# A change to a kernel

A Trainium2 kernel in Tile. Each change is traced through the code before it is run; then its result is given, and at the end why.

## The inputs

From the reference program:

~~~python
D_MODEL = 2048
BATCH = 1
SEQ = 512
DEPTH = 1
DEC_BATCH = 8
DEC_SEQ = 1
PAST_LEN = 4096
PAGE_SIZE = 128
MIX_DIM = D_MODEL
CONV_DIM = MIX_DIM // 2
CONV_GROUPS = 16
CONV_WIDTH = 3
GLA_HEADS = 4
GLA_V_DIM = MIX_DIM - CONV_DIM
GLA_QK_DIM = GLA_V_DIM // 2
GLA_DK = GLA_QK_DIM // GLA_HEADS
GLA_DV = GLA_V_DIM // GLA_HEADS
GATE_RANK = 16
GATE_TAU = 16.0
GLA_CHUNK = 64
D_FF = 5632
EPS = 1e-6
_S1 = CONV_DIM
_S2 = _S1 + CONV_DIM
_S3 = _S2 + CONV_DIM
_S4 = _S3 + GLA_QK_DIM
_S5 = _S4 + GLA_QK_DIM
_S6 = _S5 + GLA_V_DIM
_S7 = _S6 + GLA_V_DIM
IN_COLS = _S7 + GATE_RANK
kernel_name = "hybrid_shortconv_gla_convffn_step"
_drawn_inputs = setup_inputs
def setup_inputs(seed: int = 0) -> dict:
    key = jax.random.key(seed)
    ks = jax.random.split(key, 20)
    nrm = jax.random.normal
    f32 = jnp.float32
    return {
        "x_prompt": nrm(ks[0], (BATCH, SEQ, D_MODEL), f32),
        "x_sample": nrm(ks[1], (DEC_BATCH, DEC_SEQ, D_MODEL), f32),
        "state_conv": nrm(ks[2], (DEPTH, DEC_BATCH, CONV_WIDTH - 1, CONV_DIM), f32),
        "state_gla": 0.5 * nrm(ks[3], (DEPTH, DEC_BATCH, GLA_HEADS, GLA_DK, GLA_DV), f32),
        "state_ffn_conv": nrm(ks[4], (DEPTH, DEC_BATCH, CONV_WIDTH - 1, D_FF), f32),
        "norm_mix_g": 1.0 + 0.02 * nrm(ks[5], (DEPTH, D_MODEL), f32),
        "w_in": nrm(ks[6], (DEPTH, D_MODEL, IN_COLS), f32) * D_MODEL ** -0.5,
        "conv_w": nrm(ks[7], (DEPTH, CONV_WIDTH, CONV_DIM), f32) * CONV_WIDTH ** -0.5,
        "gate_w2": nrm(ks[8], (DEPTH, GATE_RANK, GLA_QK_DIM), f32) * GATE_RANK ** -0.5,
        "gate_b": 0.1 * nrm(ks[9], (DEPTH, GLA_QK_DIM), f32),
        "gla_norm_g": 1.0 + 0.02 * nrm(ks[10], (DEPTH, GLA_V_DIM), f32),
        "w_out": nrm(ks[11], (DEPTH, MIX_DIM, D_MODEL), f32) * MIX_DIM ** -0.5,
        "norm_ffn_g": 1.0 + 0.02 * nrm(ks[12], (DEPTH, D_MODEL), f32),
        "w_up": nrm(ks[13], (DEPTH, D_MODEL, 2 * D_FF), f32) * D_MODEL ** -0.5,
        "ffn_conv_w": nrm(ks[14], (DEPTH, CONV_WIDTH, D_FF), f32) * CONV_WIDTH ** -0.5,
        "ffn_conv_b": 0.02 * nrm(ks[15], (DEPTH, D_FF), f32),
        "w_down": nrm(ks[16], (DEPTH, D_FF, D_MODEL), f32) * D_FF ** -0.5,
        "final_norm_g": 1.0 + 0.02 * nrm(ks[17], (D_MODEL,), f32),
    }
def setup_inputs(seed=0):
    import zlib
    import numpy as np
    out = dict(_drawn_inputs(seed))
    spreads = {}
    factors = {'gla_norm_g': 8.0, 'norm_ffn_g': 2.92, 'ffn_conv_b': 6.702, 'final_norm_g': 2.827}
    for name, (base, spread) in spreads.items():
        noise = np.random.default_rng([zlib.crc32(name.encode()), seed]).standard_normal(out[name].shape)
        drawn = base * np.exp(spread * noise) if base else spread * noise
        out[name] = __import__('jax').numpy.asarray(drawn.astype(out[name].dtype))
    for name, factor in factors.items():
        out[name] = (out[name] * factor).astype(out[name].dtype)
    return out
~~~

## The kernel

This version passes the check below. Parts that the changes do not touch are left out, as marked.

~~~python
from collections import deque
from contextlib import ExitStack
import concourse.bass as bass
import concourse.tile as tile
from concourse import mybir
from concourse.masks import make_identity
from concourse._compat import with_exitstack
F32 = mybir.dt.float32
F32R = mybir.dt.float32r
U8 = mybir.dt.uint8
AF = mybir.ActivationFunctionType
ALU = mybir.AluOpType
PSUM = bass.MemoryType.PSUM
DRAM = bass.MemoryType.DRAM
P = 128
D = 2048
KD = D // P
NP = 512
NS = 8
T = NP + NS
HT = T // 2
NH = 4
DV = 256
RANK = 16
FF = 5632
NF = FF // P
CH = 4
EPS = 1e-6
QSCALE = 128 ** -0.5
TAU = 16.0
@with_exitstack
def trunk_kernel(
    ctx: ExitStack, tc: tile.TileContext,
    x_prompt, x_sample, state_conv, state_gla, state_ffn_conv, norm_mix_g, w_in, conv_w,
    gate_w2, gate_b, gla_norm_g, w_out, norm_ffn_g, w_up, ffn_conv_w, ffn_conv_b, w_down,
    final_norm_g,
    y_prompt, y_sample, new_conv_p, new_gla_p, new_ffn_p, new_conv_s, new_gla_s, new_ffn_s,
):
    nc = tc.nc
    x_prompt = x_prompt[0]
    x_sample = x_sample[:, 0, :]
    w_in, w_out, w_up, w_down = w_in[0], w_out[0], w_up[0], w_down[0]
    cp = ctx.enter_context(tc.tile_pool(name="consts", bufs=1))
    wp = ctx.enter_context(tc.tile_pool(name="weights", bufs=3))
    tp = ctx.enter_context(tc.tile_pool(name="tmp", bufs=8))
    dp = ctx.enter_context(tc.tile_pool(name="scratch", bufs=1, space=DRAM))
    mmp = ctx.enter_context(tc.tile_pool(name="mm", bufs=2, space=PSUM))
    def tmp():
        return tp.tile([P, T + 2], F32, tag="t", name="t")
    def two(ap):
        return ap.rearrange("p (a b) -> p a b", a=2)
    def load(w, k0, nk, c0, ncol):
        raw = wp.tile([P, 1024], F32, tag="raw", name="raw")[:, : nk * ncol]
        nc.sync.dma_start(
            raw.rearrange("p (k c) -> p k c", k=nk),
            w[k0 * P : (k0 + nk) * P, c0 : c0 + ncol].rearrange("(k p) c -> p k c", p=P),
        )
        return raw, nk
    def parts(raw, nk):
        n = raw.shape[1]
        hi = wp.tile([P, 1024], F32R, tag="hi", name="hi")[:, :n]
        lo = wp.tile([P, 1024], F32R, tag="lo", name="lo")[:, :n]
        nc.scalar.activation(hi, raw, AF.Copy)
        nc.vector.tensor_tensor(lo, raw, hi.bitcast(F32), op=ALU.subtract)
        return (
            hi.rearrange("p (k c) -> p k c", k=nk),
            lo.rearrange("p (k c) -> p k c", k=nk),
        )
    def piece(*where):
        return parts(*load(*where))
    def split(src, hi, lo, scale=None):
        if scale is None:
            nc.scalar.activation(hi, src, AF.Copy)
            nc.vector.tensor_tensor(lo, src, hi.bitcast(F32), op=ALU.subtract)
        else:
            nc.scalar.activation(hi, src, AF.Copy, scale=scale)
            nc.vector.scalar_tensor_tensor(
                lo, src, scale, hi.bitcast(F32), op0=ALU.mult, op1=ALU.subtract
            )
    HALVES = [(0, HT), (HT, HT)]
    def mm3(ps, lhs, acts, first, last, halves=HALVES):
        wh, wl = lhs
        xh, xl = acts
        for i, (w, x) in enumerate(((wh, xh), (wh, xl), (wl, xh))):
            for b, (t0, n) in enumerate(halves):
                nc.tensor.matmul(
                    ps[:, b, :n], w, x[:, t0 : t0 + n],
                    start=first and i == 0, stop=last and i == 2,
                )
    soon, queue = deque(), deque()
    def tick():
        if soon:
            soon.popleft()()
            return
        while queue:
            try:
                next(queue[0])
                return
            except StopIteration:
                queue.popleft()
    def drain():
        while soon or queue:
            tick()
    def new_mm():
        return mmp.tile([P, 2, 512], F32, tag="mm", name="mm")
    def span(ps, w, acts, k0, pk0, nk, nkt):
        for k in range(k0, k0 + nk):
            mm3(ps, (w[0][:, k - pk0, :], w[1][:, k - pk0, :]), acts[k], k == 0, k == nkt - 1)
    def group(w, c0, acts):
        ps = new_mm()
        ws = [piece(w, k0, 8, c0, P) for k0 in (0, 8)]
        for k0 in range(0, KD, 4):
            span(ps, ws[k0 // 8], acts, k0, k0 // 8 * 8, 4, KD)
            tick()
        return ps
    idn = cp.tile([P, P], F32, name="idn")
    make_identity(nc, idn)
    ones = cp.tile([P, P], F32, name="ones")
    nc.vector.memset(ones, 1.0)
    eps_t = cp.tile([P, 1], F32, name="eps_t")
    nc.vector.memset(eps_t, EPS)
    actx = ctx.enter_context(ExitStack())
    bigA = actx.enter_context(tc.tile_pool(name="bigA", bufs=1, side="right"))
    xa = [
        (
            bigA.tile([P, T], F32R, tag=f"xh{k}", name=f"xh{k}"),
            bigA.tile([P, T], F32R, tag=f"xl{k}", name=f"xl{k}"),
        )
        for k in range(KD)
    ]
    xT_d = dp.tile([KD, P, T], F32, name="xT_d")
    x1_d = dp.tile([KD, P, T], F32, name="x1_d")
    o_d = dp.tile([NH * 2, P, T], F32, name="o_d")
    v_d = dp.tile([NH, NS, DV], F32, name="v_d")
    par = cp.tile([P, 68], F32, name="par")
    parf = cp.tile([P, 176], F32, name="parf")
    stc = cp.tile([P, 8, 16], F32, name="stc")
    stf = cp.tile([P, NF, 16], F32, name="stf")
    R = cp.tile([P, T], F32, name="R")
    glr = cp.tile([32, T], F32, name="glr")
    gmix, gffn, gb, gng, cw = (
        par[:, 0:16], par[:, 16:32], par[:, 32:36], par[:, 36:44], par[:, 44:68]
    )
    fcw, fcb = parf[:, 0 : 3 * NF], parf[:, 3 * NF : 4 * NF]
    def ptt(out, a, b, op):
        nc.gpsimd.tensor_tensor(out, a, b, op=op)
    def newton(r, v, t, eng):
        eng.tensor_tensor(t, r, r, op=ALU.mult)
        eng.tensor_tensor(t, t, v, op=ALU.mult)
        eng.tensor_scalar(t, t, -0.5, 1.5, op0=ALU.mult, op1=ALU.add)
        eng.tensor_tensor(r, r, t, op=ALU.mult)
    def rsqrt(src, n, v, r, t, eng):
        nc.scalar.activation(v, src, AF.Identity, scale=1.0 / n, bias=eps_t)
        nc.scalar.activation(r, v, AF.Ln)
        nc.scalar.activation(r, r, AF.Exp, scale=-0.5)
        newton(r, v, t, eng)
    LEVELS = [64, 32, 16, 8, 4, 2, 1]
    masks = {}
    idn8 = cp.tile([P, P], U8, name="idn8")
    def make_masks(mkp):
        nc.vector.tensor_copy(idn8, idn)
        for s in LEVELS:
            mf = mkp.tile([P, P], F32, tag="mf", name="mf", bufs=2)
            nb = P // (2 * s)
            nc.gpsimd.memset(mf, 1.0)
            m3 = mf.rearrange("p (n h s) -> p n h s", n=nb, h=2)
            nc.gpsimd.memset(m3[:, :, 0, :], 0.0)
            nc.gpsimd.affine_select(
                out=m3[:, :, 1, :], in_=m3[:, :, 1, :], compare_op=ALU.is_ge, fill=0.0,
                base=0, pattern=[[-2 * s, nb], [0, s]], channel_multiplier=1,
            )
            nc.gpsimd.affine_select(
                out=m3[:, :, 1, :], in_=m3[:, :, 1, :], compare_op=ALU.is_ge, fill=0.0,
                base=s - 1, pattern=[[2 * s, nb], [0, s]], channel_multiplier=-1,
            )
            masks[s] = cp.tile([P, P], U8, name=f"mask{s}")
            nc.vector.tensor_copy(masks[s], mf)
    with ExitStack() as es:
        sp = es.enter_context(tc.tile_pool(name="start", bufs=1))
        tpp = es.enter_context(tc.tile_pool(name="startps", bufs=2, space=PSUM))
        def tps():
            return tpp.tile([P, 1024], F32, tag="tp", name="tp")
        wg = sp.tile([P, KD, P], F32R, name="wg")
        nc.gpsimd.memset(wg.bitcast(F32), 0.0)
        def low_rank_weights():
            raw = sp.tile([P, KD, RANK], F32, name="wgraw")
            nc.sync.dma_start(raw, w_in[:, 6144:6160].rearrange("(k p) c -> p k c", p=P))
            nc.scalar.activation(wg[:, :, 0:16], raw, AF.Copy)
            nc.vector.tensor_tensor(
                wg[:, :, 16:32], raw, wg[:, :, 0:16].bitcast(F32), op=ALU.subtract
            )
        def low_rank_gate(ps, k0, nk):
            for k in range(k0, k0 + nk):
                for j in range(2):
                    for b in range(2):
                        nc.tensor.matmul(
                            ps[:, b, :HT], wg[:, k, :], xa[k][j][:, b * HT : (b + 1) * HT],
                            start=k == 0 and j == 0, stop=k == KD - 1 and j == 1,
                        )
        prow = sp.tile([68, P], F32, name="prow")
        xs = sp.tile([NS, D], F32, name="xs")
        xc = [[sp.tile([P, 4, P], F32, name=f"x0{j}") for j in range(4)]]
        xc += [sp.tile([P, 4, 512], F32, name=f"xc{c}") for c in range(1, 4)]
        def load_x(dst, f0):
            n = dst.shape[2]
            nc.sync.dma_start(dst, x_prompt[:, f0 : f0 + n].rearrange("(t p) f -> p t f", p=P))
        def x_part(k, t):
            c, j = k // 4, k % 4
            return xc[0][j][:, t, :] if c == 0 else xc[c][:, t, j * P : (j + 1) * P]
        cols = (3584, 3072)
        nc.scalar.dma_start(prow[0:16, :], norm_mix_g[0].rearrange("(k p) -> k p", p=P))
# ... lines 212 to 224 left out
        first = [new_mm() for _ in cols]
        for _ in range(8):
            nc.tensor.matmul(first[0][:, 0, :P], ones, ones, start=True, stop=True)
        part = sp.tile([P, 4, 7], F32, name="part")
        parts_s = sp.tile([NS, 4], F32, name="parts_s")
        var = sp.tile([P, 5], F32, name="var")
        nc.vector.memset(var, float(D))
        gm = sp.tile([P, 16], F32, name="gm")
        ps = tps()
        nc.tensor.transpose(ps[:, :16], prow[:16, :], idn[:16, :16])
        nc.vector.tensor_copy(gm, ps[:, :16])
        def x_tile(k):
            ps = tps()
            for t in range(4):
                nc.tensor.transpose(ps[:, t * P : (t + 1) * P], x_part(k, t), idn)
            nc.tensor.transpose(ps[:, NP:T], xs[:, k * P : (k + 1) * P], idn[:NS, :NS])
            split(ps[:, :T], xa[k][0], xa[k][1], gm[:, k : k + 1])
            st = tmp()
            nc.vector.tensor_copy(st[:, :T], ps[:, :T])
            nc.sync.dma_start(xT_d[k], st[:, :T])
        srow = sp.tile([P, P], F32, name="srow")
        frow = sp.tile([64, 11 * P], F32, name="frow")
        prow2 = sp.tile([P, P], F32, name="prow2")
        prow3 = sp.tile([P, P], F32, name="prow3")
        def load_rows():
            for g in range(8):
                nc.sync.dma_start(
                    srow[16 * g : 16 * (g + 1), :],
                    state_conv[0].rearrange("b r c -> (b r) c")[:, g * P : (g + 1) * P],
# ... lines 254 to 265 left out
        def param_columns():
            ps = tps()
            nc.tensor.transpose(ps[:, :68], prow, idn[:68, :68])
            nc.tensor.transpose(ps[:, 128:256], srow, idn)
            nc.tensor.transpose(ps[:, 512:600], prow2[:88, :], idn[:88, :88])
            nc.tensor.transpose(ps[:, 600:688], prow3[:88, :], idn[:88, :88])
            nc.vector.tensor_copy(par, ps[:, :68])
            nc.vector.tensor_copy(stc.rearrange("p a b -> p (a b)"), ps[:, 128:256])
            nc.vector.tensor_copy(parf, ps[:, 512:688])
        def state_columns():
            ps = tps()
            for j in range(11):
                nc.tensor.transpose(
                    ps[:, j * 64 : (j + 1) * 64], frow[:, j * P : (j + 1) * P], idn[:64, :64]
                )
            for g in range(4):
                nc.vector.tensor_copy(
                    stf[:, g * 11 : (g + 1) * 11, :],
                    ps[:, : 11 * 64].rearrange("p (j g r) -> p j g r", j=11, g=4)[:, :, g, :],
                )
# ... lines 286 to 320 left out
        rs, tn, vv = (sp.tile([P, 5], F32, name=f"rs{i}") for i in range(3))
# ... lines 322 to 325 left out
        ps = tps()
        for t in range(4):
            nc.tensor.matmul(
                ps[:, t * P : (t + 1) * P], rs[:, t : t + 1].to_broadcast([P, P]), idn,
                start=True, stop=True,
            )
        nc.tensor.matmul(
            ps[:, NP:T], rs[:NS, 4:5].to_broadcast([NS, P]), idn[:NS, :NS],
            start=True, stop=True,
        )
        nc.vector.tensor_copy(R, ps[:, :T])
        low_rank_gate(glr_ps, 12, 4)
        nc.vector.tensor_tensor(two(glr), glr_ps[:32, :, :HT], two(R[:32, :]), op=ALU.mult)
        make_masks(sp)
    msp = ctx.enter_context(tc.tile_pool(name="misc", bufs=4, space=PSUM))
    def bank():
        return msp.tile([P, 512], F32, tag="ms", name="ms")
    def evac(ps, out, r=R):
        nc.vector.tensor_tensor(two(out), ps[:, :, :HT], two(r), op=ALU.mult)
    def conv(z, w, taps, j, st):
        c = tmp()
        tap = lambda i: w[:, i * taps + j : i * taps + j + 1]
        nc.vector.tensor_scalar(c[:, :T], z[:, 2:], tap(2), None, op0=ALU.mult)
        for i in (1, 0):
            nc.vector.scalar_tensor_tensor(
                c[:, :NP], z[:, i : i + NP], tap(i), c[:, :NP], op0=ALU.mult, op1=ALU.add
            )
            nc.vector.scalar_tensor_tensor(
                c[:, NP:T], st[:, i::2], tap(i), c[:, NP:T], op0=ALU.mult, op1=ALU.add
            )
        return c
    def rsqrt_wide(src, n, out):
        v, t = tmp(), tmp()
        for b in range(2):
            ps = bank()
            u = slice(b * HT, (b + 1) * HT)
            nc.tensor.matmul(ps[:, :HT], ones, src[:, u], start=True, stop=True)
            nc.scalar.activation(v[:, u], ps[:, :HT], AF.Identity, scale=1.0 / n, bias=eps_t)
        v, t = v[:, :T], t[:, :T]
        nc.scalar.activation(out, v, AF.Ln)
        nc.scalar.activation(out, out, AF.Exp, scale=-0.5)
        newton(out, v, t, nc.gpsimd)
    zp = ctx.enter_context(tc.tile_pool(name="zpads", bufs=1))
    zpad = [zp.tile([P, T + 2], F32, name=f"zpad{i}") for i in range(2)]
    for z in zpad:
        nc.vector.memset(z[:, 0:2], 0.0)
    zcount = [0]
    last = [None]
    def next_z():
        zcount[0] += 1
        return zpad[zcount[0] % 2]
    def keep_last(z, j, n, new_p, new_s):
        jj = j % n
        if jj == 0:
            last[0] = zp.tile([P, 10, n], F32, tag=f"last{n}", name="last", bufs=2)
        nc.gpsimd.tensor_copy(last[0][:, :, jj], z[:, NP:])
        if jj == n - 1:
            lt, c0 = last[0], (j - n + 1) * P
            def out():
                ps = bank()
                nc.tensor.transpose(
                    ps[: 10 * n, :P], lt.rearrange("p r j -> p (r j)"), idn
                )
                flat = zp.tile([110, P], F32, tag="flat", name="flat", bufs=2)
                nc.scalar.activation(flat[: 10 * n, :], ps[: 10 * n, :P], AF.Copy)
                for r in range(10):
                    dst = new_p[0, 0, r] if r < 2 else new_s[0, r - 2, 1]
                    nc.sync.dma_start(
                        dst[c0 : c0 + n * P].rearrange("(j p) -> j p", p=P),
                        flat[r * n : (r + 1) * n, :],
                    )
            soon.append(lambda: None)
            soon.append(out)
    with ExitStack() as mix:
        ya_p = mix.enter_context(tc.tile_pool(name="ya", bufs=1))
        ym = [
            (
                ya_p.tile([P, T], F32R, tag=f"yh{k}", name=f"yh{k}"),
                ya_p.tile([P, T], F32R, tag=f"yl{k}", name=f"yl{k}"),
            )
            for k in range(4)
        ]
        def conv_tile(j):
            ps = group(w_in, 1024 + j * P, xa)
            cgr = tmp()
            evac(ps, cgr[:, :T])
            ps = group(w_in, 2048 + j * P, xa)
            hr = tmp()
            evac(ps, hr[:, :T])
            z = next_z()
            ptt(z[:, 2:], cgr[:, :T], hr[:, :T], ALU.mult)
            keep_last(z, j, 8, new_conv_p, new_conv_s)
            c = conv(z, cw, 8, j, stc[:, j, :])
            ps = group(w_in, j * P, xa)
            bgr, ya = tmp(), tmp()
            evac(ps, bgr[:, :T])
            nc.vector.tensor_tensor(ya[:, :T], bgr[:, :T], c[:, :T], op=ALU.mult)
            split(ya[:, :T], ym[j][0], ym[j][1])
        with ExitStack() as gl:
            gp = gl.enter_context(tc.tile_pool(name="gla", bufs=1))
            at = gp.tile([P, 4, P], F32, name="at")
            nc.gpsimd.memset(at, 0.0)
            qm = gp.tile([P, NS, 32], F32, name="qm")
            nc.gpsimd.memset(qm, 0.0)
            sel = gp.tile([P, NS], F32, name="sel")
# ... lines 431 to 436 left out
            w2s = gp.tile([32, 512], F32, name="w2s")
            for i in range(2):
                nc.sync.dma_start(w2s[16 * i : 16 * (i + 1), :], gate_w2[0])
            done = [0]
            def v_rows(v, vt, d, c0, n):
                pb = bank()
                for c in range(c0, c0 + n):
                    nc.tensor.transpose(
                        pb[:, (c - c0) * P : (c - c0 + 1) * P], v[:, c * P : (c + 1) * P], idn
                    )
                nc.scalar.activation(
                    vt[:, c0 : c0 + n, d * P : (d + 1) * P],
                    pb[:, : n * P].rearrange("p (c k) -> p c k", c=n), AF.Copy,
                )
            def v_samples(v, h):
                ps = bank()
                for d in range(2):
                    nc.tensor.transpose(ps[:NS, d * P : (d + 1) * P], v[d][:, NP:T], idn)
                vss = gp.tile([NS, DV], F32, tag="vss", name="vss")
                nc.scalar.activation(vss, ps[:NS, :DV], AF.Copy)
                nc.sync.dma_start(v_d[h], vss)
            def gla_head(h, q, k, vt):
# ... lines 459 to 474 left out
                bc = gp.tile([P, 4, P], F32, tag="bc", name="bc")
# ... lines 476 to 480 left out
                asm = gp.tile([P, NS], F32, tag="asm", name="asm", bufs=2)
# ... lines 482 to 488 left out
                def level(s):
# ... lines 490 to 493 left out
                    e = gp.tile([P, NP], F32, tag="e", name="e", bufs=2)
                    L = gp.tile([P, NP], F32, tag="L", name="L", bufs=2)
# ... lines 496 to 505 left out
                    return L
                def scores(lhs, rhs, mask):
                    pb = bank()
                    for c in range(4):
                        nc.tensor.matmul(
                            pb[:, c * P : (c + 1) * P], lhs[:, c, :], rhs[:, c, :],
                            start=True, stop=True,
                        )
                    nc.vector.copy_predicated(
                        at, mask[:, None, :].to_broadcast([P, 4, P]),
                        pb.rearrange("p (c i) -> p c i", c=4),
                    )
                def sample_pair(b0):
                    s0 = gp.tile([P, 2, DV], F32, tag="s0", name="s0", bufs=2)
# ... lines 520 to 522 left out
                    vb = gp.tile([P, 2, DV], F32, tag="vb", name="vb", bufs=2)
# ... lines 524 to 537 left out
                def sample_out(b0, s0):
                    for i in range(2):
                        b = b0 + i
                        j = b % 4
                        nc.tensor.matmul(
                            pos[32 * j : 32 * (j + 1), :DV], qm[:, b, :], s0[:, i, :],
                            start=b < 4, stop=b >= 4, tile_position=(0, 32 * j),
                        )
# ... lines 546 to 553 left out
                for i, s in enumerate(LEVELS):
                    L = Ls[i].rearrange("p (c i) -> p c i", c=4)
# ... lines 556 to 562 left out
                    if i == len(LEVELS) - 3:
                        qb = gp.tile([P, 4, P], F32, tag="qb", name="qb")
                        nc.scalar.activation(qb, bc, AF.Exp, scale=1.0 / TAU)
                        ec = gp.tile([P, 4], F32, tag="ec", name="ec")
                        nc.gpsimd.tensor_copy(ec, qb[:, :, P - 1])
                        kc = gp.tile([P, 4, P], F32, tag="e", name="kc", bufs=2)
# ... lines 569 to 574 left out
                    if i == 6:
                        os_ = gp.tile([P, DV], F32, tag="os", name="os")
                        nc.scalar.activation(os_, pos[:, :DV], AF.Copy)
                    yield
                o = gp.tile([P, 2, T], F32, tag="o", name="o")
# ... lines 580 to 582 left out
                kt = gp.tile([P, 4, P], F32, tag="L", name="kt", bufs=2)
# ... lines 584 to 594 left out
                S = gp.tile([P, DV], F32, tag="S", name="S")
# ... lines 596 to 637 left out
            for h in range(NH):
                ps = group(w_in, 3584 + h * P, xa) if h else first[0]
                k = gp.tile([P, T], F32, tag="qk", name="k", bufs=5)
# ... lines 641 to 643 left out
                q = gp.tile([P, T], F32, tag="qk", name="q", bufs=5)
# ... lines 645 to 647 left out
                vt = gp.tile([P, 4, DV], F32, tag="vt", name="vt", bufs=2)
                v = []
                for d in range(2):
                    ps = group(w_in, 4096 + h * DV + d * P, xa)
                    t = gp.tile([P, T], F32, tag="v", name="v", bufs=2)
                    evac(ps, t)
                    v.append(t)
                    soon.append(lambda t=t, vt=vt, d=d: v_rows(t, vt, d, 0, 4))
                soon.append(lambda v=v, h=h: v_samples(v, h))
                queue.append(gla_head(h, q, k, vt))
                if h:
                    conv_tile(h - 1)
            conv_tile(NH - 1)
            assert not queue, len(queue)
        yb_p = mix.enter_context(tc.tile_pool(name="yb", bufs=1))
        ym += [
            (
                yb_p.tile([P, T], F32R, tag=f"yh{k}", name=f"yh{k}"),
                yb_p.tile([P, T], F32R, tag=f"yl{k}", name=f"yl{k}"),
            )
            for k in range(4, 8)
        ]
        for j in range(4, 8):
            conv_tile(j)
        for j in range(8):
            og, e, on = tmp(), tmp(), tmp()
            nc.sync.dma_start(on[:, :T], o_d[j])
            ps = group(w_in, 5120 + j * P, xa)
            evac(ps, og[:, :T])
            nc.scalar.activation(e[:, :T], og[:, :T], AF.Silu)
            nc.vector.tensor_tensor(e[:, :T], e[:, :T], on[:, :T], op=ALU.mult)
            y = (
                yb_p.tile([P, T], F32R, tag=f"ybh{j}", name=f"ybh{j}"),
                yb_p.tile([P, T], F32R, tag=f"ybl{j}", name=f"ybl{j}"),
            )
            split(e[:, :T], y[0], y[1])
            ym.append(y)
        ssq = cp.tile([P, T], F32, name="ssq")
        for m in range(KD):
            xt = tmp()
            nc.sync.dma_start(xt[:, :T], xT_d[m])
            ps = group(w_out, m * P, ym)
            nc.vector.tensor_tensor(
                two(xt[:, :T]), ps[:, :, :HT], two(xt[:, :T]), op=ALU.add
            )
            nc.gpsimd.dma_start(x1_d[m], xt[:, :T])
            split(xt[:, :T], xa[m][0], xa[m][1], gffn[:, m : m + 1])
            if m == 0:
                nc.scalar.activation(ssq, xt[:, :T], AF.Square)
            else:
                sq = tmp()
                nc.scalar.activation(sq[:, :T], xt[:, :T], AF.Square)
                ptt(ssq, ssq, sq[:, :T], ALU.add)
    ap_ = ctx.enter_context(tc.tile_pool(name="acc", bufs=1))
    hp_ = ctx.enter_context(tc.tile_pool(name="h", bufs=2 * CH))
    acc = [ap_.tile([P, T], F32, name=f"acc{m}") for m in range(KD)]
    soon.append(lambda: None)
    soon.append(lambda: rsqrt_wide(ssq, D, R))
    for dst, src in ((new_conv_s, state_conv), (new_ffn_s, state_ffn_conv)):
        nc.gpsimd.dma_start(dst[0, :, 0, :], src[0, :, 1, :])
    def up(t):
        ps = group(w_up, t * P, xa)
        u = next_z()
        evac(ps, u[:, 2:])
        keep_last(u, t, 11, new_ffn_p, new_ffn_s)
        c = conv(u, fcw, NF, t, stf[:, t, :])
        s = tmp()
        nc.scalar.activation(s[:, :T], c[:, :T], AF.Silu, bias=fcb[:, t : t + 1])
        ptt(s[:, :T], s[:, :T], R, ALU.mult)
        ps = group(w_up, FF + t * P, xa)
        hv = tmp()
        nc.vector.tensor_tensor(two(hv[:, :T]), ps[:, :, :HT], two(s[:, :T]), op=ALU.mult)
        hh = hp_.tile([P, T], F32R, tag="hh", name="hh")
        hl = hp_.tile([P, T], F32R, tag="hl", name="hl")
        split(hv[:, :T], hh, hl)
        return hh, hl
    NCH = NF // CH
    def down(c, hs):
        for m2 in range(0, KD, 2):
            wh, wl = piece(w_down, c * CH, CH, m2 * P, 2 * P)
            for m in (m2, m2 + 1):
                ps = new_mm()
                co = (m - m2) * P
                for i in range(CH):
                    mm3(
                        ps, (wh[:, i, co : co + P], wl[:, i, co : co + P]), hs[i],
                        i == 0, i == CH - 1,
                    )
                if c == 0:
                    x1 = tmp()
                    nc.sync.dma_start(x1[:, :T], x1_d[m])
                    prev = x1[:, :T]
                else:
                    prev = acc[m]
                nc.vector.tensor_tensor(two(acc[m]), ps[:, :, :HT], two(prev), op=ALU.add)
    nxt = []
    for c in range(NCH - 1):
        hs = nxt + [up(c * CH + i) for i in range(len(nxt), CH)]
        ahead = CH if c == NCH - 2 else 1
        nxt = [up((c + 1) * CH + i) for i in range(ahead)]
        down(c, hs)
    hs = nxt
    drain()
    actx.close()
    fp = ctx.enter_context(tc.tile_pool(name="fin", bufs=1, side="right"))
    gf = fp.tile([P, D], F32, name="gf")
    nc.gpsimd.dma_start(gf, final_norm_g.partition_broadcast(P))
    def half(t0, tiles):
        n = sum(x[1] for x in tiles)
        fin = fp.tile([P, 3, D], F32, tag="y", name="y", bufs=2)
        sums = fp.tile([P, 3, 4], F32, tag="sums", name="sums", bufs=2)
        nc.vector.memset(sums, 1.0)
        pt = [None]
        def rows(m):
            if m % 4 == 0:
                pt[0] = [bank() for _ in tiles]
            for i, (u0, un) in enumerate(tiles):
                nc.tensor.transpose(
                    pt[0][i][:un, (m % 4) * P : (m % 4 + 1) * P], acc[m][:, u0 : u0 + un], idn
                )
            if m % 4 == 3:
                b = m // 4
                for i, (u0, un) in enumerate(tiles):
                    junk = tmp()
                    nc.scalar.activation(
                        junk[:un, :512], pt[0][i][:un, :], AF.Square,
                        accum_out=sums[:un, i, b : b + 1],
                    )
                    f = fin[:un, i, b * 512 : (b + 1) * 512]
                    nc.vector.tensor_tensor(
                        f, pt[0][i][:un, :], gf[:un, b * 512 : (b + 1) * 512], op=ALU.mult
                    )
        for m2 in range(0, KD, 2):
            wh, wl = piece(w_down, (NCH - 1) * CH, CH, m2 * P, 2 * P)
            for m in (m2, m2 + 1):
                ps = new_mm()
                co = (m - m2) * P
                for i in range(CH):
                    mm3(
                        ps, (wh[:, i, co : co + P], wl[:, i, co : co + P]), hs[i],
                        i == 0, i == CH - 1, [(t0, n)],
                    )
                    if i == 1:
                        tick()
                a = acc[m][:, t0 : t0 + n]
                nc.vector.tensor_tensor(a, ps[:, 0, :n], a, op=ALU.add)
                if m:
                    rows(m - 1)
        def finish():
            rows(KD - 1)
            var, vv, rs, tn = (
                fp.tile([P, 3], F32, tag=f"fin{i}", name="fin", bufs=2) for i in range(4)
            )
            nc.vector.reduce_sum(var, sums, axis=mybir.AxisListType.X)
            rsqrt(var, D, vv, rs, tn, nc.vector)
            for b in range(4):
# ... lines 804 to 815 left out
_INS = [
# ... lines 817 to 820 left out
_OUTS = [
# ... lines 822 to 824 left out
def kernel(**inputs):
# ... lines 826 to 832 left out
    for name in _INS:
        a = _np.ascontiguousarray(inputs[name])
        arrays[f"in_{name}_dram"] = a
        args.append(
            nc.dram_tensor(
# ... lines 838 to 840 left out
    for i, shape in enumerate(_OUTS):
        args.append(
            nc.dram_tensor(f"out_{i}_dram", shape, _mybir.dt.float32, kind="ExternalOutput").ap()
# ... lines 844 to 849 left out
~~~

## The check

Each version is built for the chip and then run in the instruction-level simulator with its race detector on. The run must end, and the outputs must be finite and agree with the reference within bounds. A version can fail by a data race, a semaphore race, a deadlock, NaN or inf, wrong values, a read of memory that it has not written, or a refusal by the build. The simulator fills memory that was never written with NaN and refuses most reads of bytes that still belong to an earlier tile. Tile gives a tile its slot at its first write; tiles of one tag take their slots in the order in which the code first writes them, while other ready work may be reordered; a deadlock over slots is found when the kernel is built.

## Change 1, to the kernel above

~~~diff
--- before.py
+++ after.py
@@ -42,9 +42,13 @@
     w_in, w_out, w_up, w_down = w_in[0], w_out[0], w_up[0], w_down[0]
     cp = ctx.enter_context(tc.tile_pool(name="consts", bufs=1))
     wp = ctx.enter_context(tc.tile_pool(name="weights", bufs=3))
-    tp = ctx.enter_context(tc.tile_pool(name="tmp", bufs=8))
+    yctx = ctx.enter_context(ExitStack())
+    yt1 = yctx.enter_context(tc.tile_pool(name="yt1", bufs=1))
+    zp = yctx.enter_context(tc.tile_pool(name="zpads", bufs=1))
+    tp = yctx.enter_context(tc.tile_pool(name="tmp", bufs=8))
     dp = ctx.enter_context(tc.tile_pool(name="scratch", bufs=1, space=DRAM))
-    mmp = ctx.enter_context(tc.tile_pool(name="mm", bufs=2, space=PSUM))
+    pctx = ctx.enter_context(ExitStack())
+    mmp = pctx.enter_context(tc.tile_pool(name="mm", bufs=2, space=PSUM))
     def tmp():
         return tp.tile([P, T + 2], F32, tag="t", name="t")
     def two(ap):
@@ -77,16 +81,14 @@
             nc.vector.scalar_tensor_tensor(
                 lo, src, scale, hi.bitcast(F32), op0=ALU.mult, op1=ALU.subtract
             )
-    HALVES = [(0, HT), (HT, HT)]
-    def mm3(ps, lhs, acts, first, last, halves=HALVES):
+    def halves(t):
+        return t[:, :HT], t[:, HT:T]
+    def mm3(outs, lhs, acts, first, last):
         wh, wl = lhs
         xh, xl = acts
         for i, (w, x) in enumerate(((wh, xh), (wh, xl), (wl, xh))):
-            for b, (t0, n) in enumerate(halves):
-                nc.tensor.matmul(
-                    ps[:, b, :n], w, x[:, t0 : t0 + n],
-                    start=first and i == 0, stop=last and i == 2,
-                )
+            for o, xx in zip(outs, x):
+                nc.tensor.matmul(o, w, xx, start=first and i == 0, stop=last and i == 2)
     soon, queue = deque(), deque()
     def tick():
         if soon:
@@ -104,8 +106,9 @@
     def new_mm():
         return mmp.tile([P, 2, 512], F32, tag="mm", name="mm")
     def span(ps, w, acts, k0, pk0, nk, nkt):
+        outs = [ps[:, b, :HT] for b in range(2)]
         for k in range(k0, k0 + nk):
-            mm3(ps, (w[0][:, k - pk0, :], w[1][:, k - pk0, :]), acts[k], k == 0, k == nkt - 1)
+            mm3(outs, (w[0][:, k - pk0, :], w[1][:, k - pk0, :]), acts[k], k == 0, k == nkt - 1)
     def group(w, c0, acts):
         ps = new_mm()
         ws = [piece(w, k0, 8, c0, P) for k0 in (0, 8)]
@@ -121,16 +124,23 @@
     nc.vector.memset(eps_t, EPS)
     actx = ctx.enter_context(ExitStack())
     bigA = actx.enter_context(tc.tile_pool(name="bigA", bufs=1, side="right"))
-    xa = [
-        (
-            bigA.tile([P, T], F32R, tag=f"xh{k}", name=f"xh{k}"),
-            bigA.tile([P, T], F32R, tag=f"xl{k}", name=f"xl{k}"),
-        )
-        for k in range(KD)
-    ]
+    bctx = ctx.enter_context(ExitStack())
+    b12p = bctx.enter_context(tc.tile_pool(name="b12", bufs=1))
+    def quarter(pool, tag):
+        return pool.tile([P, HT], F32R, tag=tag, name=tag)
+    xa = []
+    for k in range(KD):
+        if k < KD // 2:
+            xa.append([(quarter(bigA, f"x{s}{k}"), quarter(b12p, f"x{s}{k}b")) for s in "hl"])
+        else:
+            xa.append(
+                [halves(bigA.tile([P, T], F32R, tag=f"x{s}{k}", name=f"x{s}{k}")) for s in "hl"]
+            )
     xT_d = dp.tile([KD, P, T], F32, name="xT_d")
     x1_d = dp.tile([KD, P, T], F32, name="x1_d")
     o_d = dp.tile([NH * 2, P, T], F32, name="o_d")
+    t_d = dp.tile([KD, P, T], F32, name="t_d")
+    h_d = dp.tile([NF, P, T], F32, name="h_d")
     v_d = dp.tile([NH, NS, DV], F32, name="v_d")
     par = cp.tile([P, 68], F32, name="par")
     parf = cp.tile([P, 176], F32, name="parf")
@@ -194,7 +204,7 @@
                 for j in range(2):
                     for b in range(2):
                         nc.tensor.matmul(
-                            ps[:, b, :HT], wg[:, k, :], xa[k][j][:, b * HT : (b + 1) * HT],
+                            ps[:, b, :HT], wg[:, k, :], xa[k][j][b],
                             start=k == 0 and j == 0, stop=k == KD - 1 and j == 1,
                         )
         prow = sp.tile([68, P], F32, name="prow")
@@ -238,7 +248,8 @@
             for t in range(4):
                 nc.tensor.transpose(ps[:, t * P : (t + 1) * P], x_part(k, t), idn)
             nc.tensor.transpose(ps[:, NP:T], xs[:, k * P : (k + 1) * P], idn[:NS, :NS])
-            split(ps[:, :T], xa[k][0], xa[k][1], gm[:, k : k + 1])
+            for b in range(2):
+                split(ps[:, b * HT : (b + 1) * HT], xa[k][0][b], xa[k][1][b], gm[:, k : k + 1])
             st = tmp()
             nc.vector.tensor_copy(st[:, :T], ps[:, :T])
             nc.sync.dma_start(xT_d[k], st[:, :T])
@@ -337,7 +348,7 @@
         low_rank_gate(glr_ps, 12, 4)
         nc.vector.tensor_tensor(two(glr), glr_ps[:32, :, :HT], two(R[:32, :]), op=ALU.mult)
         make_masks(sp)
-    msp = ctx.enter_context(tc.tile_pool(name="misc", bufs=4, space=PSUM))
+    msp = pctx.enter_context(tc.tile_pool(name="misc", bufs=4, space=PSUM))
     def bank():
         return msp.tile([P, 512], F32, tag="ms", name="ms")
     def evac(ps, out, r=R):
@@ -365,7 +376,6 @@
         nc.scalar.activation(out, v, AF.Ln)
         nc.scalar.activation(out, out, AF.Exp, scale=-0.5)
         newton(out, v, t, nc.gpsimd)
-    zp = ctx.enter_context(tc.tile_pool(name="zpads", bufs=1))
     zpad = [zp.tile([P, T + 2], F32, name=f"zpad{i}") for i in range(2)]
     for z in zpad:
         nc.vector.memset(z[:, 0:2], 0.0)
@@ -397,14 +407,11 @@
             soon.append(lambda: None)
             soon.append(out)
     with ExitStack() as mix:
-        ya_p = mix.enter_context(tc.tile_pool(name="ya", bufs=1))
-        ym = [
-            (
-                ya_p.tile([P, T], F32R, tag=f"yh{k}", name=f"yh{k}"),
-                ya_p.tile([P, T], F32R, tag=f"yl{k}", name=f"yl{k}"),
-            )
-            for k in range(4)
-        ]
+        slots = [None] * KD
+        def slot(k):
+            return [slots[k].tile([P, T], F32R, tag=f"y{s}{k}", name=f"y{s}{k}") for s in "hl"]
+        slots[:4] = [yt1] * 4
+        ym = [slot(k) for k in range(4)]
         def conv_tile(j):
             ps = group(w_in, 1024 + j * P, xa)
             cgr = tmp()
@@ -659,14 +666,8 @@
                     conv_tile(h - 1)
             conv_tile(NH - 1)
             assert not queue, len(queue)
-        yb_p = mix.enter_context(tc.tile_pool(name="yb", bufs=1))
-        ym += [
-            (
-                yb_p.tile([P, T], F32R, tag=f"yh{k}", name=f"yh{k}"),
-                yb_p.tile([P, T], F32R, tag=f"yl{k}", name=f"yl{k}"),
-            )
-            for k in range(4, 8)
-        ]
+        slots[4:] = [actx.enter_context(tc.tile_pool(name="yt2", bufs=1, side="right"))] * 12
+        ym += [slot(k) for k in range(4, 8)]
         for j in range(4, 8):
             conv_tile(j)
         for j in range(8):
@@ -676,79 +677,197 @@
             evac(ps, og[:, :T])
             nc.scalar.activation(e[:, :T], og[:, :T], AF.Silu)
             nc.vector.tensor_tensor(e[:, :T], e[:, :T], on[:, :T], op=ALU.mult)
-            y = (
-                yb_p.tile([P, T], F32R, tag=f"ybh{j}", name=f"ybh{j}"),
-                yb_p.tile([P, T], F32R, tag=f"ybl{j}", name=f"ybl{j}"),
-            )
+            y = slot(8 + j)
             split(e[:, :T], y[0], y[1])
             ym.append(y)
+        ya = [[halves(t) for t in y] for y in ym]
+        bctx.close()
         ssq = cp.tile([P, T], F32, name="ssq")
-        for m in range(KD):
+        xq = {}
+        for m in [k + o for k in range(KD // 2) for o in (0, KD // 2)]:
             xt = tmp()
             nc.sync.dma_start(xt[:, :T], xT_d[m])
-            ps = group(w_out, m * P, ym)
+            ps = group(w_out, m * P, ya)
             nc.vector.tensor_tensor(
                 two(xt[:, :T]), ps[:, :, :HT], two(xt[:, :T]), op=ALU.add
             )
             nc.gpsimd.dma_start(x1_d[m], xt[:, :T])
-            split(xt[:, :T], xa[m][0], xa[m][1], gffn[:, m : m + 1])
+            xg = tmp()[:, :T]
+            nc.scalar.activation(xg, xt[:, :T], AF.Copy, scale=gffn[:, m : m + 1])
+            if m < KD // 2:
+                q = [quarter(bigA, f"x{s}{m}") for s in "hl"]
+                split(xg[:, :HT], *q)
+                xq[1, m] = q
+                first_half = halves(xg)
+            else:
+                q = [bigA.tile([P, T], F32R, tag=f"x{s}{m}", name=f"x{s}{m}") for s in "hl"]
+                split(xg, *q)
+                xq[2, m - 8] = [t[:, :HT] for t in q]
+                xq[3, m - 8] = [t[:, HT:] for t in q]
+                (b11, b12), (b21, b22) = first_half, halves(xg)
+                t21, t34 = tmp()[:, :T], tmp()[:, :T]
+                (t2, t1), (t3, t4) = halves(t21), halves(t34)
+                nc.vector.tensor_tensor(t1, b11, b12, op=ALU.subtract)
+                nc.vector.scalar_tensor_tensor(
+                    t2, t1, -1.0, b22, op0=ALU.mult, op1=ALU.subtract
+                )
+                nc.vector.tensor_tensor(t3, b22, b12, op=ALU.subtract)
+                nc.vector.scalar_tensor_tensor(
+                    t4, t2, -1.0, b21, op0=ALU.mult, op1=ALU.subtract
+                )
+                nc.gpsimd.dma_start(t_d[m - 8], t21)
+                nc.gpsimd.dma_start(t_d[m], t34)
             if m == 0:
                 nc.scalar.activation(ssq, xt[:, :T], AF.Square)
             else:
                 sq = tmp()
                 nc.scalar.activation(sq[:, :T], xt[:, :T], AF.Square)
                 ptt(ssq, ssq, sq[:, :T], ALU.add)
-    ap_ = ctx.enter_context(tc.tile_pool(name="acc", bufs=1))
-    hp_ = ctx.enter_context(tc.tile_pool(name="h", bufs=2 * CH))
-    acc = [ap_.tile([P, T], F32, name=f"acc{m}") for m in range(KD)]
+    pctx.close()
+    upp = pctx.enter_context(tc.tile_pool(name="up", bufs=6, space=PSUM))
+    msp = pctx.enter_context(tc.tile_pool(name="misc2", bufs=2, space=PSUM))
+    wx = ctx.enter_context(ExitStack())
+    wxp = wx.enter_context(tc.tile_pool(name="sums", bufs=1))
     soon.append(lambda: None)
     soon.append(lambda: rsqrt_wide(ssq, D, R))
     for dst, src in ((new_conv_s, state_conv), (new_ffn_s, state_ffn_conv)):
         nc.gpsimd.dma_start(dst[0, :, 0, :], src[0, :, 1, :])
+    for k in range(KD):
+        t = tmp()[:, :T]
+        nc.sync.dma_start(t, t_d[k])
+        q = slot(k)
+        split(t, *q)
+        for j, x in enumerate(zip(*(halves(y) for y in q))):
+            xq[(4, 5, 6, 7)[2 * (k // 8) + j], k % 8] = list(x)
+    def weights(t):
+        raw = {}
+        def a(m, k):
+            if (m, k) not in raw:
+                w = (wxp if (m, k) == (1, 2) else wp).tile([P, 1024], F32, tag="raw", name="raw")
+                c0 = (m - 1) * FF + t * P
+                nc.sync.dma_start(
+                    w.rearrange("p (k c) -> p k c", k=8),
+                    w_up[(k - 1) * 1024 : k * 1024, c0 : c0 + P].rearrange(
+                        "(k p) c -> p k c", p=P
+                    ),
+                )
+                raw[m, k] = w
+            return raw[m, k]
+        sums = {}
+        def plus(i):
+            if i not in sums:
+                x, y = {
+                    1: lambda: (a(2, 2), a(2, 1)), 2: lambda: (plus(1), a(1, 1)),
+                    3: lambda: (a(1, 1), a(2, 1)), 4: lambda: (plus(2), a(1, 2)),
+                }[i]()
+                sums[i] = wxp.tile([P, 1024], F32, tag="s", name="s", bufs=3)
+                nc.vector.tensor_tensor(sums[i], x, y, op=ALU.add)
+            return sums[i]
+        def of(r):
+            return parts(
+                {
+                    1: lambda: a(1, 1), 2: lambda: a(1, 2), 3: lambda: plus(4),
+                    4: lambda: a(2, 2), 5: lambda: plus(1), 6: lambda: plus(2),
+                    7: lambda: plus(3),
+                }[r](), 8,
+            )
+        return of
+    INPUT = {1: 1, 2: 2, 3: 3, 4: 7, 5: 5, 6: 4, 7: 6}
     def up(t):
-        ps = group(w_up, t * P, xa)
-        u = next_z()
-        evac(ps, u[:, 2:])
-        keep_last(u, t, 11, new_ffn_p, new_ffn_s)
-        c = conv(u, fcw, NF, t, stf[:, t, :])
+        w = weights(t)
+        z = next_z()
+        au = wxp.tile([P, 3, HT], F32, tag="au", name="au")
+        a, u2, u3 = (au[:, i, :] for i in range(3))
+        v = tmp()
+        banks = {}
+        def product(r, b, more=False):
+            if not more:
+                banks[b] = upp.tile([P, 512], F32, tag="up", name="up")
+            ps = banks[b][:, :HT]
+            wh, wl = w(r)
+            for k in range(8):
+                xh, xl = xq[INPUT[r], k]
+                for i, (ww, x) in enumerate(((wh, xh), (wh, xl), (wl, xh))):
+                    nc.tensor.matmul(
+                        ps, ww[:, k, :], x, start=not more and k == 0 and i == 0,
+                        stop=k == 7 and i == 2, skip_group_check=True,
+                    )
+            tick()
+            return ps
+        def minus(out, ps, x):
+            nc.vector.scalar_tensor_tensor(
+                out, ps, -1.0, x, op0=ALU.mult, op1=ALU.subtract
+            )
+        z1, z2 = z[:, 2 : 2 + HT], z[:, 2 + HT : 2 + T]
+        v1, v2 = halves(v[:, :T])
+        r1, r2 = halves(R)
+        if t:
+            nc.scalar.activation(a, product(1, 0), AF.Copy)
+            nc.vector.tensor_tensor(u2, product(6, 1), a, op=ALU.add)
+            p5 = product(5, 2)
+            nc.vector.tensor_tensor(u3, product(7, 1, True), a, op=ALU.add)
+            p2 = product(2, 0, True)
+            minus(v2, p5, u3)
+            nc.vector.tensor_tensor(z1, p2, r1, op=ALU.mult)
+            minus(v1, product(4, 1, True), a)
+            nc.vector.tensor_tensor(z2, product(3, 2, True), u2, op=ALU.add)
+        else:
+            nc.scalar.activation(a, product(1, 0), AF.Copy)
+            p3 = product(3, 3)
+            p2 = product(2, 0, True)
+            nc.vector.tensor_tensor(u2, product(6, 1), a, op=ALU.add)
+            p5 = product(5, 2)
+            nc.vector.tensor_tensor(u2, p3, u2, op=ALU.add)
+            nc.vector.tensor_tensor(z2, p5, u2, op=ALU.add)
+            nc.vector.tensor_tensor(u3, product(7, 1, True), a, op=ALU.add)
+            minus(v2, p5, u3)
+            minus(v1, product(4, 1, True), a)
+            nc.vector.tensor_tensor(z1, p2, r1, op=ALU.mult)
+        nc.vector.tensor_tensor(z2, z2, r2, op=ALU.mult)
+        keep_last(z, t, 11, new_ffn_p, new_ffn_s)
+        c = conv(z, fcw, NF, t, stf[:, t, :])
         s = tmp()
         nc.scalar.activation(s[:, :T], c[:, :T], AF.Silu, bias=fcb[:, t : t + 1])
         ptt(s[:, :T], s[:, :T], R, ALU.mult)
-        ps = group(w_up, FF + t * P, xa)
+        h = tmp()
+        nc.vector.tensor_tensor(h[:, :T], v[:, :T], s[:, :T], op=ALU.mult)
+        nc.gpsimd.dma_start(h_d[t], h[:, :T])
+    for t in range(NF):
+        up(t)
+    drain()
+    wx.close()
+    pctx.close()
+    actx.close()
+    mmp = pctx.enter_context(tc.tile_pool(name="mm2", bufs=2, space=PSUM))
+    msp = pctx.enter_context(tc.tile_pool(name="misc3", bufs=4, space=PSUM))
+    CD = 8
+    actx = ctx.enter_context(ExitStack())
+    ap_ = actx.enter_context(tc.tile_pool(name="acc", bufs=1))
+    hp_ = actx.enter_context(tc.tile_pool(name="h", bufs=2 * CD))
+    acc = [ap_.tile([P, T], F32, name=f"acc{m}") for m in range(KD)]
+    def h_tile(t):
         hv = tmp()
-        nc.vector.tensor_tensor(two(hv[:, :T]), ps[:, :, :HT], two(s[:, :T]), op=ALU.mult)
+        nc.sync.dma_start(hv[:, :T], h_d[t])
         hh = hp_.tile([P, T], F32R, tag="hh", name="hh")
         hl = hp_.tile([P, T], F32R, tag="hl", name="hl")
         split(hv[:, :T], hh, hl)
         return hh, hl
-    NCH = NF // CH
-    def down(c, hs):
-        for m2 in range(0, KD, 2):
-            wh, wl = piece(w_down, c * CH, CH, m2 * P, 2 * P)
-            for m in (m2, m2 + 1):
-                ps = new_mm()
-                co = (m - m2) * P
-                for i in range(CH):
-                    mm3(
-                        ps, (wh[:, i, co : co + P], wl[:, i, co : co + P]), hs[i],
-                        i == 0, i == CH - 1,
-                    )
-                if c == 0:
-                    x1 = tmp()
-                    nc.sync.dma_start(x1[:, :T], x1_d[m])
-                    prev = x1[:, :T]
-                else:
-                    prev = acc[m]
-                nc.vector.tensor_tensor(two(acc[m]), ps[:, :, :HT], two(prev), op=ALU.add)
-    nxt = []
-    for c in range(NCH - 1):
-        hs = nxt + [up(c * CH + i) for i in range(len(nxt), CH)]
-        ahead = CH if c == NCH - 2 else 1
-        nxt = [up((c + 1) * CH + i) for i in range(ahead)]
-        down(c, hs)
-    hs = nxt
+    NCD = (NF - CH) // CD
+    for c in range(NCD):
+        hs = [[halves(x) for x in h_tile(c * CD + i)] for i in range(CD)]
+        for m in range(KD):
+            w = piece(w_down, c * CD, CD, m * P, P)
+            ps = new_mm()
+            span(ps, w, hs, 0, 0, CD, CD)
+            if c == 0:
+                x1 = tmp()
+                nc.sync.dma_start(x1[:, :T], x1_d[m])
+                prev = x1[:, :T]
+            else:
+                prev = acc[m]
+            nc.vector.tensor_tensor(two(acc[m]), ps[:, :, :HT], two(prev), op=ALU.add)
+    hs = [h_tile(NCD * CD + i) for i in range(CH)]
     drain()
-    actx.close()
     fp = ctx.enter_context(tc.tile_pool(name="fin", bufs=1, side="right"))
     gf = fp.tile([P, D], F32, name="gf")
     nc.gpsimd.dma_start(gf, final_norm_g.partition_broadcast(P))
@@ -778,14 +897,14 @@
                         f, pt[0][i][:un, :], gf[:un, b * 512 : (b + 1) * 512], op=ALU.mult
                     )
         for m2 in range(0, KD, 2):
-            wh, wl = piece(w_down, (NCH - 1) * CH, CH, m2 * P, 2 * P)
+            wh, wl = piece(w_down, NF - CH, CH, m2 * P, 2 * P)
             for m in (m2, m2 + 1):
                 ps = new_mm()
                 co = (m - m2) * P
                 for i in range(CH):
                     mm3(
-                        ps, (wh[:, i, co : co + P], wl[:, i, co : co + P]), hs[i],
-                        i == 0, i == CH - 1, [(t0, n)],
+                        [ps[:, 0, :n]], (wh[:, i, co : co + P], wl[:, i, co : co + P]),
+                        [[x[:, t0 : t0 + n]] for x in hs[i]], i == 0, i == CH - 1,
                     )
                     if i == 1:
                         tick()
~~~

### Trace

1. Hunks in order.
- Pools: `yctx` holds `yt1`, `zpads`, `tmp`, now opened right after `weights`; PSUM pool `mm` moves into `pctx`.
- `mm3`, `span`: take lists of output and activation halves.
- `xa`: for k < 8, quarters in `bigA` and a new pool `b12`; for k >= 8, full tiles. New DRAM tiles `t_d`, `h_d`.
- `low_rank_gate`, `x_tile`: index the halves.
- `misc` goes to `pctx`; `zp` is no longer opened late; `ym` is built from `slot` in `yt1`, then in `yt2` on the right.
- w_out loop: m order 0, 8, 1, 9, ...; writes `xq`, `t_d`.
- `up`: seven block products, PSUM pools `up` (6) and `misc2` (2), SBUF pool `sums`.
- Down: new PSUM pools, `CD = 8`, pools `acc` and `h` with `bufs=2 * CD`, activations reloaded from `h_d`.
- `half`: `mm3` call in the new form.

2. Is the seven-product algebra right? Code gives t1 = b11-b12, t2 = -t1-b22 = b12-b11-b22, t3 = b22-b12, t4 = -t2-b21. The reload puts t2, t1 at 4, 5 and t3, t4 at 6, 7, and `INPUT` sends product 4 to t4, 5 to t1, 6 to t2, 7 to t3. Weight sums are S1 = a21+a22, S2 = S1+a11, S3 = a11+a21, S4 = S2+a12.
z2 = p1+p6+p5+p3: the a11 terms give b11+(b12-b11-b22)+b22 = b12, a21 and a22 cancel, and a12 gives b22. That is C12.
v2 = -(p1+p5+p6+p7): a21 gives b12, a22 gives b22, a11 vanishes. That is C22.
v1 = -(p1+p6+p7+p4): a21 gives b11, a22 gives b21. z1 = p1+p2 is C11. All four blocks agree.

3. Do the continued banks accumulate? For t > 0, bank 1 takes product 6 with `start` at k = 0, i = 0, then products 7 and 4 with `more=True`, so no start. The Trainium skill's PSUM page says such a matmul adds where the written bit is set, and a starting matmul clears the bits of its own bank. Each `upp` tile [P,512] F32 is 2 KiB, a whole bank, so another product's start clears nothing here. The vector read into `u2` between products 6 and 7 is a tracked dependency on the same tile. For t = 0, product 3 has its own bank 3 and is added through `u2`; the sum is the same.

4. PSUM count: `up` 6 + `misc2` 2 = 8 banks, after `pctx.close()` released `mm` (2 x 2) and `misc` (4). The down stage has 2 x 2 + 4 = 8. `bank()` and `new_mm()` read the rebound closure names, so the deferred `out` and `rsqrt_wide` use open pools.

5. Is `R` rewritten before `up(0)` uses it? `soon` holds a no-op and `rsqrt_wide`; product 1 ticks the first and product 3 the second. `z1` is multiplied by `r1` after product 4, so the write precedes the read in the code. For `up(1)` and later, R stands.

6. Does the w_out loop overwrite `xa` safely? The matmuls read `ya`, not `xa`; `quarter(bigA, f"x{s}{m}")` reuses the one slot of that tag after the last group on `xa`. `b12` is closed only after `ym` is complete. Pool order on the left is yt1, zpads, tmp, b12, and the gla pool is already gone at `bctx.close()`, so b12 is on top. For m = 8, `first_half` is the pair written at m = 0: the order 0, 8, 1, 9 supplies it.

7. Operands: `minus` reads one PSUM and one SBUF tensor; every other new vector instruction has at most one PSUM input. GpSimd touches no PSUM in the new lines. `h_d[t]` is written for t = 0..43 before `h_tile` reads 0..39 and then 40..43.

8. SBUF, up stage, in bytes per partition, with tiles rounded to 32. Consts: idn 512, ones 512, eps 32, par 288, parf 704, stc 512, stf 2816, R 2080, glr 2080, idn8 128, masks 896, ssq 2080 = 12640. Weights 9 x 4096 = 36864. yt1 8 x 2080 = 16640. zpads 2 x 2112 + 640 + 896 + 1024 = 6784. tmp 8 x 2112 = 16896. Permanent sum: 89824.
bigA 16 x 1056 + 16 x 2080 = 50176; yt2 24 x 2080 = 49920; sums 4096 + 12288 + 3136 = 19520. Total 209440, against about 208 KiB (212992) usable by the skill's SBUF page. That fits narrowly.

9. Start stage: 89824 + 50176 + b12 16 x 1056 = 16896 gives 156896. The printed `start` tiles: wg 8192, wgraw 1024, prow 512, xs 8192, x0 8192, xc 24576, srow 512, frow 5632, prow2 and prow3 1024, mf 1024 = 58880; the small ones (part 128, parts_s, var, gm, rs 0-2) come to at least 384. Total about 216160, some 3 KiB over 212992. Unrounded sizes save little: 8 bytes on tp and zpad quarters, about 0.8 KiB. Before the change, yt1 and zpads were not open here, so the total was about 23 KiB lower. This is a likely refusal, though the exact usable figure is given only as approximate.

10. Down and final stage: after `actx.close()` bigA and yt2 are gone, and the permanent 89824 stays, since no printed line closes `yctx`. acc 16 x 2080 = 33280. `h` has two tags, hh and hl, with `bufs=2 * CD` = 16 each: 32 x 2080 = 66560. Sum 189664. Then `fin` opens on the right with both still open: `acc` and `hs` are read inside `half`. gf 8192; y [P,3,2048] F32 = 24576, `bufs=2` = 49152. Total 247008 before `sums` and the small tiles.
Does a close come in between? The new `actx` holds acc and h, and the only `actx.close()` stands before it is created; the removed line `-    actx.close()` was the old one. Even the whole 224 KiB = 229376 is exceeded by over 17000 bytes.
The passing code at this place: 12640 + 36864 + 16896 + 6784 = 73184, plus acc 33280 and h 16 x 2080 = 33280, is 139744; with fin 57344 it was 197088, which fits. The growth is 16640 (yt1 kept) plus 33280 (h doubled).

11. Could the pool need less? The loop makes 8 h tiles per chunk and 44 altogether, so all 16 slots of each tag are used, and the four in `hs` live into `half`. The left-out tail of `half` may release things later, but `fin` is opened above it. The order of rotation does not shrink the pool.

12. Weighing: algebra, PSUM accumulation, ordering and operand rules hold as traced. Space does not: the final stage asks for about 241 KiB per partition against about 208 usable, and the start stage is also slightly over by this sum. Both are met at build, on every schedule, before any simulation. The forecast is a refusal by the build for lack of SBUF.

Verdict before the run: the build refuses it (chance of passing: 6 in 100).

### Result

The version was refused by the build.

~~~text
ValueError: Not enough space for pool "start" with 57.84375 kb per partition, max_allocated=0 in MemoryType.SB. There was 54.625 kb per partition left
  Pool allocated at kernel.py:189
  line 965, in kernel: trunk_kernel(tc, *args)
~~~

## Trying a fix

Step 9 found this: `start` wants 57.84375 kb with 54.625 left, because `yt1` and `zpads` open first. Step 10's final-stage excess also needs mending: close those two pools, shorten `h`. The `gla` pool's printed tiles nearly fill its room, so `ssq` moves to `yt2`.

~~~diff
--- before.py
+++ after.py
@@ -43,8 +43,5 @@
     cp = ctx.enter_context(tc.tile_pool(name="consts", bufs=1))
     wp = ctx.enter_context(tc.tile_pool(name="weights", bufs=3))
-    yctx = ctx.enter_context(ExitStack())
-    yt1 = yctx.enter_context(tc.tile_pool(name="yt1", bufs=1))
-    zp = yctx.enter_context(tc.tile_pool(name="zpads", bufs=1))
-    tp = yctx.enter_context(tc.tile_pool(name="tmp", bufs=8))
+    tp = ctx.enter_context(tc.tile_pool(name="tmp", bufs=8))
     dp = ctx.enter_context(tc.tile_pool(name="scratch", bufs=1, space=DRAM))
     pctx = ctx.enter_context(ExitStack())
@@ -126,5 +123,5 @@
     bigA = actx.enter_context(tc.tile_pool(name="bigA", bufs=1, side="right"))
     bctx = ctx.enter_context(ExitStack())
-    b12p = bctx.enter_context(tc.tile_pool(name="b12", bufs=1))
+    b12p = bctx.enter_context(tc.tile_pool(name="b12", bufs=1, side="right"))
     def quarter(pool, tag):
         return pool.tile([P, HT], F32R, tag=tag, name=tag)
@@ -377,4 +374,7 @@
         nc.scalar.activation(out, out, AF.Exp, scale=-0.5)
         newton(out, v, t, nc.gpsimd)
+    yctx = ctx.enter_context(ExitStack())
+    yt1 = yctx.enter_context(tc.tile_pool(name="yt1", bufs=1))
+    zp = yctx.enter_context(tc.tile_pool(name="zpads", bufs=1))
     zpad = [zp.tile([P, T + 2], F32, name=f"zpad{i}") for i in range(2)]
     for z in zpad:
@@ -667,5 +667,5 @@
             conv_tile(NH - 1)
             assert not queue, len(queue)
-        slots[4:] = [actx.enter_context(tc.tile_pool(name="yt2", bufs=1, side="right"))] * 12
+        slots[4:] = [actx.enter_context(tc.tile_pool(name="yt2", bufs=1))] * 12
         ym += [slot(k) for k in range(4, 8)]
         for j in range(4, 8):
@@ -683,5 +683,5 @@
         ya = [[halves(t) for t in y] for y in ym]
         bctx.close()
-        ssq = cp.tile([P, T], F32, name="ssq")
+        ssq = slots[4].tile([P, T], F32, name="ssq")
         xq = {}
         for m in [k + o for k in range(KD // 2) for o in (0, KD // 2)]:
@@ -839,4 +839,5 @@
     pctx.close()
     actx.close()
+    yctx.close()
     mmp = pctx.enter_context(tc.tile_pool(name="mm2", bufs=2, space=PSUM))
     msp = pctx.enter_context(tc.tile_pool(name="misc3", bufs=4, space=PSUM))
@@ -844,5 +845,5 @@
     actx = ctx.enter_context(ExitStack())
     ap_ = actx.enter_context(tc.tile_pool(name="acc", bufs=1))
-    hp_ = actx.enter_context(tc.tile_pool(name="h", bufs=2 * CD))
+    hp_ = actx.enter_context(tc.tile_pool(name="h", bufs=CD + CH))
     acc = [ap_.tile([P, T], F32, name=f"acc{m}") for m in range(KD)]
     def h_tile(t):
~~~

The start stage drops by about 25 KB. With `yt1` and `zpads` closed, `ssq` moved and 12 slots per `h` tag, the final stage comes to about 205400 bytes. `b12` on the right tops `bigA` when closed, and `yt2` on the left lies below `sums`. The up stage stays near 209600, a narrow margin. Left-out `gla` tiles and the seven-product rounding, never yet run, are the remaining risks. Chance of passing: 72 in 100.

The patched version passed the check.

The run confirms that every stage now fits and that the seven-product path meets the bounds; the patched version was not run on a chip. The patch cures the fault for the check. It gives up four slots in each `h` tag, so less of the next chunk can be loaded ahead. Moving `ssq` rested on a guess at left-out `gla` tiles; no run tested it alone, so its need is not proven.

## Why change 1 failed

Pools open at one time must fit together in a partition; the message gives this rule, the code the sizes. Before the change `zpads` opened only after the `start` block, `ya` opened inside `mix` and closed with it, and `h` had 8 slots per tag. The same rule decides the final stage, which the message here does not show: there `yt1` stayed open and `h` had doubled.

On a chip. The build refuses this version, so no program exists and nothing reaches a chip.

The trace in hindsight. Step 9 decided it. Two figures in it are false. "at least 384" should be 352 (128 + 32 + 32 + 64 + 96). "8 bytes on tp and zpad quarters" should be 24 bytes on each `tmp` and zpad tile and 16 on each quarter.

The result settles the doubt over the approximate limit. Step 10's total recounts to 247008 bytes; the refused build does not show it. In the patched version the same sum is 204864, and the run passes. The passing run is consistent with steps 2 to 7. Step 11 notes the left-out tail of `half`, without resting on it.

To carry over. When a change opens pools earlier, keeps them longer or enlarges them, add up in bytes every pool open at each stage, the start stage included, with padded tiles times `bufs`.
